# A change to a kernel

A Trainium2 kernel in raw Bass. Each change is traced through the code before it is run; then its result is given, and at the end why.

## The inputs

From the reference program:

~~~python
D_MODEL = 1024
BATCH = 1
SEQ = 256
DEPTH = 2
GRID_W = 64
CTX_LEN = 256
N_HEADS = 8
Q_LORA = 256
KV_LORA = 128
QK_NOPE = 64
QK_ROPE = 32
V_HEAD = 64
ATT_WIDTH = N_HEADS * V_HEAD
ATT_SCALE = (QK_NOPE + QK_ROPE) ** -0.5
ROPE_BASE = 10000.0
Q_BLOCK = 128
FOURIER_WIDTH = 256
POOL_WINDOWS = (2, 4, 8, 16)
POOL_GROUP = 64
POOL_WIDTH = POOL_GROUP * len(POOL_WINDOWS)
N_BRANCH = 3
IN_WIDTH = Q_LORA + KV_LORA + QK_ROPE + FOURIER_WIDTH + POOL_WIDTH + N_BRANCH * D_MODEL
SPLITS = (Q_LORA, Q_LORA + KV_LORA, Q_LORA + KV_LORA + QK_ROPE,
          Q_LORA + KV_LORA + QK_ROPE + FOURIER_WIDTH,
          Q_LORA + KV_LORA + QK_ROPE + FOURIER_WIDTH + POOL_WIDTH)
PEER_HEADS = 8
N_KEYS = 128
N_EXPERTS = N_KEYS * N_KEYS
PEER_QDIM = 256
PEER_TOPK = 16
TOKEN_BLOCK = 128
EPS = 1e-6
N_A_LAYERS = DEPTH // 2
N_B_LAYERS = DEPTH - N_A_LAYERS
D_FF = ((8 * D_MODEL // 3) + 127) // 128 * 128
CONV_WIDTH = 31
HEAD_DIM = 128
N_HEADS_2 = D_MODEL // HEAD_DIM
def setup_inputs(seed=0):
    out = dict(first_inputs(seed))
    for name, value in second_inputs(seed + 1).items():
        if name != "x":
            out[name + "_2"] = value
    return out
def setup_inputs(seed=0):
    import zlib
    import numpy as np
    out = dict(_drawn_inputs(seed))
    spreads = {}
    factors = {'norm1_g': 4.396,
     'norm2_g': 3.109,
     'b_gate': 8.0,
     'q_norm_g': 8.0,
     'kv_norm_g': 8.0,
     'pool_scale': 5.797,
     'ffn_norm_post_2': 3.587,
     'mix_norm_pre_2': 2.995,
     'mix_norm_post_2': 2.841,
     'kv_norm_2': 4.578}
    for name, (base, spread) in spreads.items():
        noise = np.random.default_rng([zlib.crc32(name.encode()), seed]).standard_normal(out[name].shape)
        drawn = base * np.exp(spread * noise) if base else spread * noise
        out[name] = __import__('jax').numpy.asarray(drawn.astype(out[name].dtype))
    for name, factor in factors.items():
        out[name] = (out[name] * factor).astype(out[name].dtype)
    return out
~~~

## The kernel

This version passes the check below. Parts that the changes do not touch are left out, as marked.

~~~python
from contextlib import ExitStack
import numpy as np
import concourse.bass as bass
from concourse import mybir
P = 128
D = 1024
KT = D // P
TOK = 256
TT = TOK // P
EPS = 1e-6
H = 8
NOPE, ROPE, VH = 64, 32, 64
# ... lines 13 to 15 left out
WA = QLORA + KVLORA + ROPE
# ... lines 17 to 22 left out
GROUPS = P // GROUP
# ... lines 24 to 33 left out
GELU_A = 0.044715
RUNS = {"c0": (1, 0), "x0": (0, 0), "x1": (0, 1), "c1": (1, 1)}
GATHERS = [(r, t) for r in ("x0", "c0", "x1") for t in range(TT)]
GATHER_NO = {g: n for n, g in enumerate(GATHERS)}
JOINED = (1, 2, 3, 5)
SUM_AT = 6
# ... lines 40 to 53 stand in the diff
RANKS = [(0, 8, 1, 9, 2, 3, 10, 4, 5, 6, 7, 11), (0, 1, 2, 3, 8, 4, 5, 6, 7, 9)]
def set_mark(t, n):
    return len(SETS[0]) * t + n + 1
def scoring(r):
    return [[("take", r)], [("pq", r, 0)], [("pq", r, 1)], [("pq", r, 2)], routes(r, 0, (0, 8))]
def begin(r, slots):
    slots[0] += [("pq", r, 3), ("pq", r, 4)] + routes(r, 0, (1,))
    slots[1] += [("pq", r, 5)] + routes(r, 0, (9,)) + [("pq", r, c) for c in (6, 7, 8)]
    ranks = routes(r, 0, RANKS[0][4:])
    for n, take in ((2, 1), (3, 1), (4, 2), (5, 2), (6, 2), (7, 1), (8, 1), (9, 1), (10, 1), (11, 1), (12, 2), (13, 1)):
        slots[n] += ranks[0:take]
        ranks = ranks[take:]
    assert not ranks
def during(r, slots):
    out = []
    for t in range(TT):
        n, mine = 0, slots[t * 2 * GROUPS:(t + 1) * 2 * GROUPS]
        while n < GROUPS:
# ... lines 72 to 75 left out
            out.append(("gather", r, t, n, m, mine[2 * n], mine[2 * n + 1]))
            n = m
        if (r, t) == ("x1", 0):
            out.append(("fb", r, t))
        out.append(("fin", r, t))
    return out
def beside_x0():
    slots = [[] for _ in range(2 * TT * GROUPS)]
    def place(n, st, step=1):
        for i, s in enumerate(st):
# ... lines 86 to 99 stand in the diff
    while at < 64:
        take = 2 if at % 2 == 0 else 1
        slots[at] += ranks[0:take]
        ranks = ranks[take:]
        at += 1
    return slots, ranks
def beside_c0(late):
    slots = [[] for _ in range(2 * TT * GROUPS)]
    def place(n, st, step=1):
        for i, s in enumerate(st):
            slots[n + i * step].extend(s if isinstance(s, list) else [s])
    place(0, late)
    at = len(late)
    for n, st in enumerate(routes("c0", 1, RANKS[1])):
# ... lines 114 to 122 stand in the diff
def beside_x1():
    slots = [[] for _ in range(2 * TT * GROUPS)]
    begin("x1", slots)
    for n, st in enumerate(routes("x1", 1, RANKS[1][0:5])):
        slots[14 + n + n // 2].append(st)
    for n, st in enumerate(routes("x1", 1, RANKS[1][5:])):
        slots[32 + n + n // 2].append(st)
    for n, st in enumerate([("final", 0), ("pre", "f0", 0), ("hT2", "f0", 0), ("fb", "x1", 1)] + [("upper",), ("lower",)] * AHEAD):
        slots[48 + 2 * n].append(st)
    return slots
def flat(pieces):
    return [st for p in pieces for st in p]
def interleave(a, b):
    out, k = [], 0
    for n, st in enumerate(a):
        out.append(st)
        while k < (n + 1) * len(b) // len(a):
            out.append(b[k])
            k += 1
    return out
def mods(l, ccs):
    return [("mod", l, cc) for cc in ccs]
# ... lines 145 to 151 stand in the diff
    mix = [fine[n] + fine[n + 1] for n in range(0, 20, 2)] + fine[20:]
    o += flat([x + y for x, y in zip(mix, m)] + scoring("x0"))
    assert len(mix) == len(m)
    slots, late = beside_x0()
    o += during("x0", slots) + during("c0", beside_c0(late))
    k = keys_stages("c1")
    o += k + flat(heads("x1") + mixing("x1") + scoring("x1"))
    return o + during("x1", beside_x1()) + [("final", 1)]
# ... lines 160 to 171 left out
BLOCKS = ["f0", "cv", "f1", "f2", "at", "f3"]
def block_stages(tag):
    return {"f": [("gu", tag), ("dn", tag)], "c": [("cin",), ("ln",), ("cout",)], "a": [("qkv",), ("moba",), ("ao",)]}[tag[0]]
def seam(tag, then):
    if not tag:
        return [("pre", then, 1), ("hT2", then, 1)]
    if not then:
        return [("post", tag, t) for t in range(TT)]
    return [("post", tag, 0), ("pre", then, 0), ("upper",), ("post", tag, 1), ("hT2", then, 0), ("pre", then, 1), ("hT2", then, 1), ("lower",)]
# ... lines 181 to 184 left out
NORMS = [("final", 0), ("pre", "f0", 0), ("final", 1)] + [st for st in ORDER2 if st[0] in ("pre", "post")]
SS2_AT = {st: 2 * n for n, st in enumerate(NORMS)}
X2_AT = {st: 2 * n for n, st in enumerate([st for st in NORMS if st[0] != "pre"])}
H2_AT, _h = {}, 0
for _st in NORMS:
    if _st[0] == "pre":
        H2_AT[_st] = _h
        _h += 4 if _st[1] == "at" else 2
def x2_before(tag, t):
    n = BLOCKS.index(tag)
    return X2_AT["post", BLOCKS[n - 1], t] if n else X2_AT["final", t]
# ... lines 196 to 210 left out
MARKS = {
    "h": (2, ["c0", "x0", "x1", "c1"]),
    "ckn": (2, ["c0", "x0", "x1", "c1"]),
    "krr": (2, ["c0", "x0", "x1", "c1"]),
    "cqn": (2, ["x0", "c0", "x1"]),
    "qr": (2, ["x0", "x1"]),
    "nmax": (16, ["x0", "c0", "x1"]),
    "pn": (16, ["x0", "c0", "x1"]),
    "mixT": (4, ["x0", "c0", "x1"]),
    "resid": (4, ["x0", "c0", "x1"]),
    "mixBC": (4, ["x1"]),
    "topd": (6, ["x0", "c0", "x1"]),
    "route": (6, ["x0", "c0", "x1"]),
    "fin": (2, ["x0", "c0", "x1"]),
    "ss": (4, ["c0", "x0", "x1", "c1"]),
    "kvss": (2, ["c0", "x0", "x1", "c1"]),
    "qss": (2, ["x0", "c0", "x1"]),
    "tope": (6, ["x0", "c0", "x1"]),
}
def mark_base(name, run):
    per, runs = MARKS[name]
    return per * runs.index(run)
def chunks_of(st):
# ... lines 234 to 240 stand in the diff
        return [("wA", (l, st[2]), 4 * WA)]
    if name == "kv":
        return [("wukv", (l,), D)] if st[2] == 2 else []
    if name == "zF":
        return [("wZ", (l, st[2]), SLOT_W)]
    if name == "four":
# ... lines 247 to 249 left out
    if name == "gate":
# ... lines 251 to 253 left out
    if name == "ybc":
        return [("wO", (l, st[2], slice(None), slice(SLOT_W // 2, SLOT_W)), SLOT_W // 2)]
    if name == "gpre":
# ... lines 257 to 266 left out
    for st in STAGES:
# ... lines 268 to 270 left out
def chunk_slots(count):
    wide, slots, last, used = first_chunks(), [], {}, {}
    for n in range(count):
        s = n % (SLOTS + ROW_SLOTS) if n < wide else min(range(SLOTS), key=lambda m: last[m])
        slots.append((s, used.get(s, 0), last.get(s)))
        last[s], used[s] = n, used.get(s, 0) + 1
    return slots
def build(nc, A, out):
# ... lines 279 to 291 left out
    with ctx:
        x = [sb("x_in", [P, TT, D]), sb("x_ctx", [P, TT, D])]
        h = [sb("h_in", [P, TT, D]), sb("h_ctx", [P, TT, D])]
        hT = sb("hT", [P, KT, TOK])
# ... lines 296 to 298 left out
        amul, junk = keysT[:, 0:D], keysT[:, D:2 * D]
        mb = sb("mb", [P, D])
        wring = sb("wring", [P, SLOTS, SLOT_W])
        rows = sb("rows", [P, GROUP, D])
        zA = [sb("zA_in", [P, TT, WA]), sb("zA_ctx", [P, TT, WA])]
# ... lines 304 to 318 left out
        ss = sb("ss", [P, 8])
# ... lines 320 to 338 left out
        at = [0]
# ... lines 340 to 346 left out
        at[0] = 2 * 1536
        sg = part(3 * 512).rearrange("p (j n) -> p j n", j=3)
        mtmp = part(512)
        at[0] = 0
        mixT = part(KT * TOK).rearrange("p (k n) -> p k n", k=KT)
        at[0] = 3072 + 2048
# ... lines 353 to 358 left out
        at[0] = 3072 + 2048
# ... lines 360 to 364 left out
        at[0] = 0
# ... lines 366 to 372 left out
        fa, fb, ia, ib = (part(P) for _ in range(4))
# ... lines 374 to 399 left out
        at[0] = 0
# ... lines 401 to 403 left out
        at[0] = 0
# ... lines 405 to 419 left out
        at[0] = KT * TOK
# ... lines 421 to 442 left out
        mark = {n: sem(n) for n in MARKS}
# ... lines 444 to 469 left out
        slots = chunk_slots(len(plan))
# ... lines 471 to 473 left out
        def at_mark(eng, name, run, n):
            eng.wait_ge(mark[name], mark_base(name, run) + n)
# ... lines 476 to 480 left out
        def release(ins, key):
            ins.then_inc(bank_free[job_bank[key]], 1)
        def taken(eng, run, banks):
            for b in banks:
                eng.wait_ge(bank_free[b], taken_at[run if run == "x1" else "x0", b])
        def norm_mark(run, k, n):
            firsts = {"c0": 0, "x0": 1, "x1": 4, "c1": 5}
            return (firsts[run] if k == 0 else {"x0": 2, "c0": 3, "x1": 6}[run]) * 2 + n
# ... lines 489 to 507 left out
        def _(pe):
# ... lines 509 to 528 left out
            def chunk():
                n = chunk_no[0]
                chunk_no[0] += 1
                s, no, _ = slots[n]
# ... lines 533 to 537 left out
            def bcast(key, run, j, half):
                s, l = RUNS[run]
                cc = 2 * j + half
                at_evac(pe, ("mod", l, cc))
# ... lines 542 to 546 left out
            def mod(l, cc):
# ... lines 548 to 557 left out
                        qd = 32 * n
                        last = pe.matmul(ps[qd:qd + 2, UPB, :], cvec[:, k, :], w[:, n * 512:(n + 1) * 512],
                                         start=(k == 0), stop=(k == KT - 1), tile_position=(0, qd))
                ended(last, ("mod", l, a, pair))
                if pair == 3:
                    for n in range(4):
# ... lines 564 to 572 stand in the diff
            def hT_(run, k):
                s = RUNS[run][0]
                hT_now[0] = (run, k)
                for a in range(2):
                    for t in range(TT):
                        if k == 2:
                            pass
                        elif t == 0:
                            pe.wait_ge(mark["h"], norm_mark(run, k, a + 1))
                        else:
                            at_evac(pe, ("bh", run, k, a))
                        b = job(("hT", run, k, t, a))
                        for j in range(4):
                            last = pe.transpose(b[:, j * P:(j + 1) * P], h[s][:, t, (4 * a + j) * P:(4 * a + j + 1) * P], ident[:, :])
                        ended(last, ("hT", run, k, t, a))
            def hT_ready():
                for t in range(TT):
                    for a in range(2):
                        at_evac(pe, ("hT", *hT_now[0], t, a))
# ... lines 592 to 603 left out
            def zA_(run, c):
                hT_ready()
                token_major([("zA", run, t) for t in range(TT)], hT, WA, c)
            def kv(run, step):
# ... lines 608 to 613 left out
                elif step == 2:
                    w = chunk()
                    at_evac(pe, ("ckT", run))
                    for t in range(TT):
                        for half in range(2):
                            key = ("kv", run, t, half)
# ... lines 620 to 631 left out
            def zF(run, c):
# ... lines 633 to 635 left out
            def four(run, step):
# ... lines 637 to 673 left out
            def q_(run, step):
# ... lines 675 to 705 left out
            def att(run, i):
# ... lines 707 to 751 left out
            def gpre(run, dp, j):
# ... lines 753 to 761 left out
            def gate(run, dp, part_):
# ... lines 763 to 784 left out
            def ybc(run, dp):
# ... lines 786 to 789 left out
            def out_(run, half, c):
# ... lines 791 to 794 left out
            def pq(run, c):
                if c == 0:
                    hT_ready()
                if c == 1:
                    pe.wait_ge(ld_keys, 16 * (["x0", "c0", "x1"].index(run) + 1))
# ... lines 800 to 866 left out
            def fb(run, t):
# ... lines 868 to 897 left out
            def hT2(tag, t):
                for gi, src in enumerate([h[1], h[0]] if tag == "at" else [h[0]]):
                    for a in range(2):
                        key = ("hT2", tag, gi, t, a)
                        b = job2(key)
                        pe.wait_ge(h2m, H2_AT["pre", tag, t] + 2 * gi + a + 1)
# ... lines 904 to 1051 left out
            def qkv():
                for name, gi in (("k2", 0), ("v2", 0), ("q2", 1)):
                    hT2_ready("at", gi)
                    src = (hkT_2, hT_2)[gi]
                    if name == "v2":
                        token_major2("at", src, "v2")
# ... lines 1058 to 1072 left out
            def moba():
                for t in range(TT):
                    for half in range(2):
                        at_evac(pe, ("v2", "at", t, half))
# ... lines 1077 to 1090 left out
                    ended(last, ("pT2", hh))
                    if hh:
                        weighted(hh - 1)
                weighted(H2 - 1)
            def ao():
                for hh in range(H2):
# ... lines 1097 to 1103 stand in the diff
                    if name in program:
                        program[name](*args)
            run_stages(ORDER + ORDER2)
            assert chunk_no[0] == len(plan) == len(chunk_done)
            assert chunk2_no[0] == len(plan_2) == len(chunk2_done)
        @block.scalar
        def _(act):
# ... lines 1111 to 1115 left out
            def copy(dst, src, key, scale=None):
                release(act.activation(dst, src, ACT.Copy) if scale is None else act.activation(dst, src, ACT.Copy, scale=scale), key)
            def squares(src, n, scratch):
                return act.activation(scratch, src, ACT.Square, accum_out=ss[:, n:n + 1])
            def start():
                act.wait_ge(ld_const, 16 * 7)
                act.activation(cth[:, :, :], cvec[:, :, :], ACT.Tanh, scale=0.5).then_inc(silu_t, 1)
            def norm(run, k):
                s = RUNS[run][0]
                if k:
                    at_mark(act, "resid", run, 4)
                elif RUNS[run][1] == 0:
                    act.wait_ge((ld_x, ld_c)[s], 16)
                else:
                    at_mark(act, "fin", ("x0", "c0")[s], 2)
                for t in range(TT):
                    squares(x[s][:, t, :], t, h[s][:, t, :]).then_inc(mark["ss"], 1)
            def hT_(run, k):
                s = RUNS[run][0]
                for a in range(2):
                    for t in range(TT):
                        key = ("hT", run, k, t, a)
                        b = at_mm(act, key)
                        copy(hT[:, 4 * a:4 * a + 4, t * P:(t + 1) * P], b.rearrange("p (j n) -> p j n", j=4), key)
            def zA_(run, c):
                if c == 0:
                    return
                s = RUNS[run][0]
                for t in range(TT):
                    key = ("zA", run, t)
                    b = at_mm(act, key)
                    copy(zA[s][:, t, :], b[:, 0:WA], key)
            def kv(run, step):
                s, l = RUNS[run]
                if step == 0:
                    for t in range(TT):
                        at_evac(act, ("zA", run, t))
                        squares(zA[s][:, t, QLORA:QLORA + KVLORA], 2 + t, ckn[:, t, :]).then_inc(mark["kvss"], 1)
# ... lines 1154 to 1173 left out
            def zF(run, c):
# ... lines 1175 to 1177 left out
            def four(run, step):
# ... lines 1179 to 1187 left out
                for pair in range(2):
                    last = act.activation(ypT[:, pair * TOK:(pair + 1) * TOK], b[:, pair * TOK:(pair + 1) * TOK], ACT.Copy,
                                          scale=vecs[:, 29 * l + 3 + pair:29 * l + 4 + pair])
                release(last, ("G", run))
            def q_(run, step):
                s, l = RUNS[run]
                if step == 0:
                    for t in range(TT):
                        squares(zA[s][:, t, 0:QLORA], 4 + t, cqn[:, t, :]).then_inc(mark["qss"], 1)
# ... lines 1197 to 1212 left out
            def att(run, i):
# ... lines 1214 to 1243 left out
            def gpre(run, dp, j):
# ... lines 1245 to 1255 left out
            def gate(run, dp, part_):
# ... lines 1257 to 1260 left out
            def out_(run, half, c):
# ... lines 1262 to 1272 left out
            def route(run, t, k, part_):
                if k >= 8 and part_ == 0:
                    hs = slice(*SETS[t][k - 8])
                    at_mark(act, "topd", run, set_mark(t, k - 8))
                    act.activation(te[:, hs, :], te[:, hs, :], ACT.Exp).then_inc(mark["tope"], 1)
            def tokens(G):
# ... lines 1279 to 1283 left out
                act.wait_ge(mark["h"], norm_mark(run, 1, 2))
                for half in range(2):
                    at_evac(act, ("bh", run, 1, half))
                for half in range(2):
                    cols = slice(half * 512, (half + 1) * 512)
                    act.activation(h_ps[:, cols], h[RUNS[run][0]][:, t, cols], ACT.Copy).then_inc(h_copied, 1)
            def take(run):
                tokens(GATHER_NO[run, 0])
            def gather(run, t, n0, n1, beside_a, beside_b):
                G = GATHER_NO[run, t]
                def diags(g):
# ... lines 1295 to 1297 left out
                    for j in range(GROUP):
                        if not (G == 0 and is_group(g, 0)):
                            act.wait_ge(upp_done, 8 * g + (P * G - GROUP + j + 1))
                        act.activation(quad_w[:, j, :], quad_id, ACT.Copy, scale=act_moved[:, j:j + 1]).then_inc(diag_ready, 1)
                def tanh(g):
                    act.wait_ge(gelu_in, g + (GROUPS * G + 1))
                    act.activation(th8[:, :], g2[:, :], ACT.Tanh, scale=GELU_C).then_inc(gelu_th, 1)
# ... lines 1305 to 1316 left out
            def fb(run, t):
# ... lines 1318 to 1328 left out
            def final(t):
# ... lines 1330 to 1335 left out
            def pre(tag, t):
# ... lines 1337 to 1340 left out
            def upper(n=1):
# ... lines 1342 to 1350 left out
            def hT2(tag, t):
# ... lines 1352 to 1355 left out
            def gu(tag):
                m0, r0, n0 = gu_base[tag]
                with act.Fori(0, TURNS) as i:
                    for j in range(TURN):
# ... lines 1360 to 1363 left out
                        act.activation(fth[:, j, :], ps[:, b, 0:TOK], ACT.Tanh, scale=0.5).then_inc(gate_th, 1)
                split_no[0] += TURN * TURNS
                for j in range(FT - TURN * TURNS):
                    upper()
                    act.activation(fth[:, j, :], at_mm(act, ("gu", tag, j))[:, 0:TOK], ACT.Tanh, scale=0.5).then_inc(gate_th, 1)
# ... lines 1369 to 1378 left out
            def cin():
                act.wait_ge(conv_h, 1)
                def weights(n0, n1):
                    for k in range(n0, n1):
# ... lines 1383 to 1387 left out
                        act.activation(diag[:, k % DIAGS, :], ident[:, :], ACT.Copy, scale=vec2[:, w:w + 1]).then_inc(tap_ready, 1)
                for c in range(8):
# ... lines 1390 to 1394 left out
                    act.activation(ctmp[:, c % 2, :], b[:, TOK:2 * TOK], ACT.Tanh, bias=vec2[:, 8 + c:9 + c], scale=0.5).then_inc(conv_th, 1)
# ... lines 1396 to 1405 left out
            def ln():
# ... lines 1407 to 1410 left out
                for c in range(8):
                    act.wait_ge(ln_d, 3 + c // 4)
                    act.activation(uth[:, c, :], uc[:, c, :], ACT.Tanh, bias=vec2[:, 280 + c:281 + c], scale=vec2[:, 272 + c:273 + c]).then_inc(ln_t, 1)
# ... lines 1414 to 1448 left out
            program = {"pre": pre, "hT2": hT2, "gu": gu, "dn": dn, "cout": cout, "ao": ao, "post": post, "cin": cin, "ln": ln, "qkv": qkv, "moba": moba,
                       "start": start, "norm": norm, "hT": hT_, "zA": zA_, "kv": kv, "zF": zF, "four": four, "q": q_, "att": att,
                       "gate": gate, "gpre": gpre, "out": out_, "pq": pq, "take": take, "route": route, "gather": gather, "fb": fb, "fin": fin, "final": final, "upper": upper}
# ... lines 1452 to 1457 left out
        def _(dve):
# ... lines 1459 to 1463 left out
            def rsqrt(dst, src, n, width):
                var, t, y = nwt[:, 0:n], nwt[:, 2:2 + n], nwi[:, 2:2 + n].bitcast(f32)
                v(dve.tensor_scalar(var, src, 1.0 / width, EPS, ALU.mult, ALU.add))
                v(dve.tensor_single_scalar(nwi[:, 0:n], var.bitcast(i32), 1, ALU.logical_shift_right))
                v(dve.tensor_scalar(nwi[:, 2:2 + n], nwi[:, 0:n], -1.0, 1597463007.0, ALU.mult, ALU.add))
                for i in range(NEWTON):
                    v(dve.scalar_tensor_tensor(t, y, -0.5, y, ALU.mult, ALU.mult))
                    v(dve.tensor_tensor(t, t, var, ALU.mult))
                    v(dve.scalar_tensor_tensor(dst if i == NEWTON - 1 else y, t, 1.5, y, ALU.add, ALU.mult))
            tails = [0]
            def tail_rsqrt(at_, t, width, factor=1.0):
                c = factor / width
                dve.wait_ge(ss2, SS2_AT[at_] + 1)
                v(dve.tensor_scalar(nwt[:, 4 + t:5 + t], ss[:, 2 * t:2 * t + 1], c, factor * EPS, ALU.mult, ALU.add))
                dve.wait_ge(ss2, SS2_AT[at_] + 2)
                dve.scalar_tensor_tensor(nwt[:, 6 + t:7 + t], ss[:, 2 * t + 1:2 * t + 2], c, nwt[:, 4 + t:5 + t], ALU.mult, ALU.add).then_inc(var_ready, 1)
                tails[0] += 1
            def first_rsqrt(at_):
                dve.wait_ge(ss2, SS2_AT[at_] + 2)
                v(dve.tensor_tensor(nwt[:, 4:5], ss[:, 0:1], ss[:, 1:2], ALU.add))
                rsqrt(ss[:, 6:7], nwt[:, 4:5], 1, D)
# ... lines 1485 to 1490 left out
            def mod(l, cc):
# ... lines 1492 to 1495 left out
                for c in range(cc - 3, cc + 1):
                    key = ("mod", l, c)
                    b = at_mm(dve, key)
                    qd, a = 32 * (c % 4), c // 4
                    m = mrows[l][qd:qd + 2, a, :]
                    ins = dve.tensor_tensor(m, m, b[qd:qd + 2, :], ALU.add)
                    if c == cc:
                        release(ins, key)
# ... lines 1504 to 1513 stand in the diff
                    cols = slice(half * 512, (half + 1) * 512)
# ... lines 1515 to 1520 stand in the diff
                    ins = dve.scalar_tensor_tensor(h[s][:, t, :], x[s][:, t, :], ss[:, 6 + t:7 + t], amul[:, :], ALU.mult, ALU.mult)
                    if t == TT - 1:
                        ins.then_inc(gain_used, 1)
                        dve.wait_ge(gain_used, gains[0])
                    else:
                        v(ins)
                for half in range(2):
                    cols = slice(half * 512, (half + 1) * 512)
                    key = ("bh", run, k, half)
                    b = at_mm(dve, key)
                    dve.tensor_tensor(h[s][:, 0, cols], h[s][:, 0, cols], b, ALU.add).then_inc(mark["h"], 1)
                    release(dve.tensor_tensor(h[s][:, 1, cols], h[s][:, 1, cols], b, ALU.add), key)
            def rotate(src, dst, t, heads, signal):
                cs = rope[:, t, 0:16].rearrange("p (r e) -> p r e", r=2).unsqueeze(1).broadcast_to([P, heads, 2, 8])
                sn = rope[:, t, 16:32].rearrange("p (r e) -> p r e", r=2).unsqueeze(1).broadcast_to([P, heads, 2, 8])
                s5 = src.rearrange("p h (r two e) -> p h r two e", r=2, two=2)
                d5 = dst.rearrange("p h (r two e) -> p h r two e", r=2, two=2)
                t4 = [rtmp[:, n, 0:heads * 16].rearrange("p (h r e) -> p h r e", h=heads, r=2) for n in range(4)]
# ... lines 1539 to 1544 left out
            def kv(run, step):
                if step:
                    return
                s = RUNS[run][0]
                at_mark(dve, "kvss", run, 2)
                rsqrt(ss[:, 6:8], ss[:, 2:4], 2, KVLORA)
                for t in range(TT):
                    dve.tensor_scalar(ckn[:, t, :], zA[s][:, t, QLORA:QLORA + KVLORA], ss[:, 6 + t:7 + t], None, ALU.mult).then_inc(mark["ckn"], 1)
                for t in range(TT):
                    kr = zA[s][:, t, QLORA + KVLORA:WA].unsqueeze(1)
# ... lines 1555 to 1557 left out
                    dve.tensor_copy(kd[:, :, NOPE:QK], kr.broadcast_to([P, H, ROPE])).then_inc(mark["krr"], 1)
            def q_(run, step):
                s = RUNS[run][0]
                if step == 0:
                    at_mark(dve, "qss", run, 2)
                    rsqrt(ss[:, 6:8], ss[:, 4:6], 2, QLORA)
                    for t in range(TT):
                        dve.tensor_scalar(cqn[:, t, :], zA[s][:, t, 0:QLORA], ss[:, 6 + t:7 + t], None, ALU.mult).then_inc(mark["cqn"], 1)
                elif step == 2 and s == 0:
                    for t in range(TT):
# ... lines 1568 to 1570 left out
                        rotate(qv, qv, t, H, lambda ins: ins.then_inc(mark["qr"], 1))
                        at_mark(dve, "qr", run, t + 1)
            def att(run, i):
# ... lines 1574 to 1576 left out
                if nk == 2:
                    b = at_mm(dve, ("s", run, i)).rearrange("p (t n) -> p t n", t=TT)
                    c = 2 * (i % 2)
                    dve.tensor_reduce(nmax[:, c:c + 2], b, axis=AX.X, op=ALU.max, negate=True).then_inc(mark["nmax"], 2)
                for t in range(TT if nk == 4 else 0):
                    key = ("s", run, i, t)
                    c = 2 * (i % 2) + t
                    dve.tensor_reduce(nmax[:, c:c + 1], at_mm(dve, key)[:, 0:nk * P], axis=AX.X, op=ALU.max, negate=True).then_inc(mark["nmax"], 1)
                for t in range(TT):
# ... lines 1586 to 1592 left out
                    dve.tensor_scalar(pp, pp, rinv[:, c:c + 1], None, ALU.mult).then_inc(mark["pn"], 1)
            def gate(run, dp, part_):
                if part_ < 3:
                    return
                if run == "x1":
# ... lines 1598 to 1600 left out
                    release(dve.scalar_tensor_tensor(m, pair_of(gate_at(run, dp, 0)), 1.0, pair_of(at_mm(dve, key)), ALU.add, ALU.mult), key)
                    at_evac(dve, key)
                    dve.tensor_tensor(m, m, pair_of(gate_at(run, dp, 1)), ALU.add).then_inc(mark["mixT"], 1)
                    return
                for j in range(3):
# ... lines 1606 to 1610 left out
                    release(dve.scalar_tensor_tensor(tmp if j else m, pair_of(gate_at(run, dp, j)), 1.0, b, ALU.add, ALU.mult), key)
# ... lines 1612 to 1614 left out
                    elif j == 2:
                        dve.tensor_tensor(m, m, tmp, ALU.add).then_inc(mark["mixT"], 1)
            def ybc(run, dp):
                kept = pair_of(gate_at(run, dp, 1))
                tmp = pair_of(zA[0].rearrange("p t n -> p (t n)")[:, 0:512])
                for j in (1, 2):
                    key = ("y", run, dp, j)
                    at_evac(dve, ("g", run, dp, j))
                    release(dve.scalar_tensor_tensor(kept if j == 1 else tmp, pair_of(gate_at(run, dp, j)), 1.0, pair_of(at_mm(dve, key)),
# ... lines 1624 to 1626 left out
                dve.tensor_tensor(kept, kept, tmp, ALU.add).then_inc(mark["mixBC"], 1)
                at_mark(dve, "mixBC", run, no)
            def out_(run, half, c):
                if c == 0:
                    return
                s = RUNS[run][0]
                cols = slice(half * 512, (half + 1) * 512)
                at_evac(dve, ("bm", run, half))
# ... lines 1635 to 1643 stand in the diff
                v(dve.match_replace(src, val[:, 0:8], src, NEG))
                v(dve.max(val[:, 8:16], src))
                v(dve.max_index(ind[:, 8:16], val[:, 8:16], src))
            def moved_rows(t, of, l, cols):
                for i in range(QUADS):
# ... lines 1649 to 1652 left out
            def route(run, t, k, part_):
                l = RUNS[run][1]
# ... lines 1655 to 1668 left out
                if part_ == 0:
# ... lines 1670 to 1674 left out
                    dve.tensor_copy(fb[:, cols], pa[:, cols]).then_inc(mark["topd"], 1)
# ... lines 1676 to 1679 left out
                for which, f, i_ in ((0, fa, ia), (1, fb, ib))[part_:part_ + 1]:
# ... lines 1681 to 1691 left out
                dve.tensor_tensor(gates[t][:, cols].rearrange("p (h k) -> p h k", k=TOP), te[:, hs, :],
                                  tsum[:, hs].unsqueeze(2).broadcast_to([P, heads_, TOP]), ALU.mult).then_inc(mark["route"], 1)
                at_mark(dve, "route", run, no)
            def gather(run, t, n0, n1, beside_a, beside_b):
                s = RUNS[run][0]
# ... lines 1697 to 1739 left out
            def weighted_sum(half):
                if half == 0:
                    return dve.tensor_tensor(mb[:, 0:512], ps[:, UPB, :], mb[:, 0:512], ALU.mult)
                for at_ in (0, 2 * QUAD):
                    here, there = slice(at_, at_ + 2 * QUAD), slice(2 * QUAD - at_, 4 * QUAD - at_)
                    ins = dve.tensor_tensor(mb[here, 512:D], ps[there, UPB + 1, :], mb[here, 512:D], ALU.mult)
# ... lines 1746 to 1753 left out
            def residual(run, t):
                s = RUNS[run][0]
                dve.wait_ge(sum_read, GATHER_NO[run, t] + 1)
                dve.tensor_tensor(x[s][:, t, :], x[s][:, t, :], mb[:, :], ALU.add).then_inc(mark["fin"], 1)
                at_mark(dve, "fin", run, t + 1)
            def fin(run, t):
# ... lines 1760 to 1763 left out
                if run == "x1" and t == TT - 1:
# ... lines 1765 to 1767 left out
                    for half in range(2):
                        cols = slice(half * 512, (half + 1) * 512)
                        v(weighted_sum(half))
                        dve.tensor_tensor(x[s][:, t, cols], x[s][:, t, cols], mb[:, cols], ALU.add).then_inc((fin_half, mark["fin"])[half], 1)
# ... lines 1772 to 1778 left out
            def final(t):
# ... lines 1780 to 1786 left out
                for half in range(2):
                    cols = slice(half * 512, (half + 1) * 512)
                    dve.scalar_tensor_tensor(x[0][:, t, cols], x[0][:, t, cols], ss[:, 6 + t:7 + t], gain[:, cols], ALU.mult, ALU.mult).then_inc(x2, 1)
            def pre(tag, t):
# ... lines 1791 to 1803 left out
                for dst, g in sets:
                    for half in range(2):
                        cols = slice(half * 512, (half + 1) * 512)
                        dve.scalar_tensor_tensor(dst[:, t, cols], x[0][:, t, cols], ss[:, 6 + t:7 + t], g[:, cols], ALU.mult, ALU.mult).then_inc(h2m, 1)
                dve.wait_ge(h2m, H2_AT["pre", tag, t] + 2 * len(sets))
# ... lines 1809 to 1811 left out
            def lower(n=1):
# ... lines 1813 to 1822 left out
            def hT2(tag, t):
# ... lines 1824 to 1874 left out
            def post(tag, t):
# ... lines 1876 to 1890 left out
                for half in range(2):
                    cols = slice(half * 512, (half + 1) * 512)
                    dve.scalar_tensor_tensor(x[0][:, t, cols], h[1][:, t, cols], ss[:, 6 + t:7 + t], x[0][:, t, cols], ALU.mult, ALU.add).then_inc(x2, 1)
            def cin():
                dve.wait_ge(ld_vec2, 16 * 2)
                v(dve.memset(upad[:, :, 0:PAD], 0.0))
                dve.memset(ones, 1.0 / D).then_inc(ones_set, 1)
# ... lines 1898 to 1900 left out
                def tap(c, j):
                    w = vec2[:, 16 + j * 8 + c:17 + j * 8 + c]
                    if j:
                        dve.wait_ge(dve_step, at_[c])
                        ins = dve.scalar_tensor_tensor(uc[:, c, :], upad[:, c, j:j + TOK], w, uc[:, c, :], ALU.mult, ALU.add)
# ... lines 1906 to 1953 left out
            def biased(hh):
# ... lines 1955 to 1960 left out
                for t in range(TT):
                    own[0] += 1
                    at_.append(own[0])
# ... lines 1964 to 1970 left out
            def moba():
                def lower_out(hh):
                    key = ("pv2", hh)
                    dve.wait_ge(att2_hi, hh + 1)
                    release(dve.tensor_tensor(attT_2[1][:, hh, :], at_mm(dve, key)[:, 0:TOK], attT_2[0][:, hh, :].bitcast(f32), ALU.subtract), key)
                for hh in range(H2):
# ... lines 1977 to 1979 left out
                    for t in range(TT):
# ... lines 1981 to 1983 left out
                        at_.append(own[0])
# ... lines 1985 to 1987 left out
                        dve.wait_ge(dve_step, at_[t])
                        pp = p2[:, hh % 4, t, :]
                        dve.tensor_scalar(pp, pp, rinv[:, c:c + 1], None, ALU.mult).then_inc(p2_ready, 1)
                    if hh >= 2:
                        lower_out(hh - 2)
# ... lines 1993 to 1999 stand in the diff
                    if name in program:
                        program[name](*args)
            run_stages(ORDER + ORDER2)
        @block.sync
        def _(sp):
# ... lines 2005 to 2010 left out
            def chunks(k):
                for _ in range(k):
                    c = n[0]
                    n[0] += 1
                    s, _, before = slots[c]
# ... lines 2016 to 2019 left out
            def load_gain(vec):
# ... lines 2021 to 2023 left out
                sp.dma_start(gain[:, :], vec.unsqueeze(0).broadcast_to([P, D])).then_inc(ld_gain, 16)
            def per_stage(name, *args):
                if name in ("kv", "q"):
                    return int(args[1] == 2)
                return {"mod": 2, "zA": 1, "zF": 1, "four": 2 - args[-1] if name == "four" else 0, "gate": 1, "gpre": 1, "ybc": 1, "out": 1}.get(name, int(name == "pq" and args[1] < 8))
# ... lines 2029 to 2035 stand in the diff
                        load_gain(A["final_g"])
                elif name == "pq" and args[1] == 0:
                    prev = {"x0": None, "c0": "x0", "x1": "c0"}[args[0]]
                    if prev:
                        sp.wait_ge(mm_done, mm_at["sc", prev, 7])
                    chunks(1)
                    sp.wait_ge(gain_used, gains[0])
                    sp.dma_start(keysT[:, :], A["keysT"][RUNS[args[0]][1]]).then_inc(ld_keys, 16)
                else:
                    chunks(per_stage(name, *args))
                if name == "mod" and args == [0, 3]:
                    sp.dma_start(x[0][:, :, :], A["x"].rearrange("(t p) d -> p t d", p=P)).then_inc(ld_x, 16)
            n2, stage_at = [0], 0
            def slot2_free(c):
                if c >= SLOTS2:
                    sp.wait_ge(mm_done, chunk2_done[c - SLOTS2])
                elif c < SLOTS:
                    last = max(m for m in range(len(plan)) if slots[m][0] == c)
# ... lines 2054 to 2063 left out
            def pre_gain(n):
                if n < len(BLOCKS):
                    tag = BLOCKS[n]
                    sp.wait_ge(pre_used, n) if n > 1 else sp.wait_ge(x2, X2_AT["final", 1] + 2)
                    src = A["ffn_pre"][int(tag[1])] if tag[0] == "f" else A["mix_pre"][0] if tag == "cv" else A["kv_norm"]
                    sp.dma_start(gain[:, :], src.unsqueeze(0).broadcast_to([P, D])).then_inc(pre_in, 16)
                    if tag == "at":
                        sp.dma_start(second_gain, A["mix_pre"][1].unsqueeze(0).broadcast_to([P, D])).then_inc(second_in, 16)
            def post_gain(n):
# ... lines 2073 to 2078 left out
                sp.dma_start(mb[:, :], src.unsqueeze(0).broadcast_to([P, D])).then_inc(post_in, 16)
            chunks2_to(SLOTS)
            sp.wait_ge(mm_done, mm_at["hT", "c1", 0, 1, 1])
            sp.dma_start(first_gain, A["ffn_pre"][0].unsqueeze(0).broadcast_to([P, D])).then_inc(first_in, 16)
# ... lines 2083 to 2123 left out
        def _(pool):
            copies = [0]
            def gather(run, t):
                G = GATHER_NO[run, t]
                if G == 0:
                    pool.wait_ge(mm_done, max(chunk_done[n] for n in range(len(plan)) if slots[n][0] >= SLOTS))
# ... lines 2130 to 2195 left out
            for n, norm in enumerate(NORMS[2:]):
                t = norm[-1]
                pool.wait_ge(var_ready, n + 1)
                pool.tensor_tensor(ss[:, 6 + t:7 + t], nwt[:, 6 + t:7 + t], minus_half[:, 0:1], ALU.pow).then_inc(rs_ready, 1)
# ... lines 2200 to 2216 left out
    half = ROPE // 2
# ... lines 2218 to 2232 left out
    cols = lambda v: v.reshape(-1, P).T
# ... lines 2234 to 2285 left out
~~~

## The check

Each version is built for the chip and then run in the instruction-level simulator with its race detector on. The run must end, and the outputs must be finite and agree with the reference within bounds. A version can fail by a data race, a semaphore race, a deadlock, NaN or inf, wrong values, a read of memory that it has not written, or a refusal by the build. The simulator fills memory that was never written with NaN and refuses most reads of bytes that still belong to an earlier tile.

## Change 1, to the kernel above

~~~diff
--- before.py
+++ after.py
@@ -40,14 +40,14 @@
 QUAD = 32
 QUADS = P // QUAD
 def keys_stages(r):
-    return [("norm", r, 0), ("hT", r, 0), ("zA", r, 0), ("zA", r, 1)] + [("kv", r, k) for k in range(4)]
+    return [("scale", r, 0), ("norm", r, 0), ("hT", r, 0), ("zA", r, 0), ("zA", r, 1)] + [("kv", r, k) for k in range(4)]
 def branches(r):
     return [[("zF", r, 0)], [("zF", r, 1)], [("four", r, 0), ("q", r, 0)], [("four", r, 1), ("q", r, 1)], [("q", r, 2)], [("q", r, 3)]]
 def heads(r):
     return [[("att", r, i)] for i in range(H + 2)]
 def mixing(r):
     gates_ = [[("gate", r, dp, part)] for dp in range(4) for part in (range(4) if r != "x1" else (3,))]
-    return gates_ + [[("out", r, half, c)] for half in range(2) for c in range(2)] + [[("norm", r, 1)], [("hT", r, 1)]]
+    return gates_ + [[("out", r, half, c)] for half in range(2) for c in range(2)] + [[("scale", r, 1), ("norm", r, 1)], [("hT", r, 1)]]
 def routes(r, t, ks):
     return [("route", r, t, k, part) for k in ks for part in range(2)]
 SETS = [[(0, 1), (1, 2), (2, 4), (4, 8)], [(0, 4), (4, 8)]]
@@ -86,14 +86,15 @@
             slots[n + i * step].extend(s if isinstance(s, list) else [s])
     begin("x0", slots)
     for n, st in enumerate(routes("x0", 1, RANKS[1])):
-        slots[14 + n // 2].append(st)
+        slots[14 + n // 2 + (n > 5)].append(st)
     slots[2].append(("hT", "c0", 2))
     early = [("gpre", "c0", dp, j) for dp in range(4) for j in range(3)]
     place(2, early[0:9], 2)
-    place(26, branches("c0"))
-    place(32, heads("c0"))
+    slots[24].append(("scale", "c0", 1))
+    place(25, branches("c0"))
+    place(31, heads("c0"))
     place(32, early[9:], 2)
-    place(42, [("gate", "c0", dp, 3) for dp in range(4)] + [("out", "c0", half, c) for half in range(2) for c in range(2)])
+    place(41, [("gate", "c0", dp, 3) for dp in range(4)] + [("out", "c0", half, c) for half in range(2) for c in range(2)])
     place(50, [("norm", "c0", 1), ("hT", "c0", 1)] + [("pq", "c0", c) for c in range(9)])
     ranks = routes("c0", 0, RANKS[0])
     at = 55
@@ -114,9 +115,11 @@
         slots[at + n - (n + 1) // 5].append(st)
     at += 16
     k = keys_stages("x1")
-    place(3, k[0:4] + [("gpre", "x1", dp, j) for dp in range(3) for j in (1, 2)], 2)
+    slots[2].append(k[0])
+    slots[4].append(k[1])
+    place(5, k[2:5] + [("gpre", "x1", dp, j) for dp in range(3) for j in (1, 2)], 2)
     assert at < 30
-    place(at, [k[4:6]] + k[6:])
+    place(at, [k[5:7]] + k[7:])
     place(32, branches("x1") + [("gpre", "x1", dp, 0) for dp in range(3)], 2)
     place(50, [("ybc", "x1", 0), ("ybc", "x1", 1), ("gpre", "x1", 3, 1), ("gpre", "x1", 3, 2), ("ybc", "x1", 3), ("ybc", "x1", 2), ("gpre", "x1", 3, 0)], 2)
     return slots
@@ -145,7 +148,7 @@
 def order():
     o = [("start",)] + mods(0, range(4))
     x = branches("x0")
-    units = [[st] for st in keys_stages("c0") + keys_stages("x0")] + [x[0] + x[1], x[2] + x[3]] + x[4:] + heads("x0")
+    units = [[st] if st[0] != "norm" else [("scale", *st[1:]), st] for r in ("c0", "x0") for st in keys_stages(r)[1:]] + [x[0] + x[1], x[2] + x[3]] + x[4:] + heads("x0")
     o += flat(interleave(units, [[st] for st in mods(0, range(4, 12))]))
     m = [[st] for st in mods(1, range(12))]
     fine = mixing("x0")
@@ -234,7 +237,7 @@
     name = st[0]
     if name == "mod":
         return [("wmod", (st[1], 2 * st[2] + n), SLOT_W) for n in range(2)]
-    if name in ("start", "final", "pre", "hT2", "fb", "upper", "lower"):
+    if name in ("start", "final", "pre", "hT2", "fb", "upper", "lower", "scale"):
         return []
     l = RUNS[st[1]][1]
     if name == "zA":
@@ -564,9 +567,10 @@
                         key = ("mod", l, 4 * a + n)
                         mm_at[key], job_bank[key], job_use[key] = count[0], UPB, uses[UPB]
                 chunk_end(2)
-            def norm(run, k):
+            def scale(run, k):
                 for half in range(2):
                     bcast(("bs", run, k, half), run, 1 + 3 * k, half)
+            def norm(run, k):
                 for half in range(2):
                     bcast(("bh", run, k, half), run, 3 * k, half)
             hT_now = [None]
@@ -1097,7 +1101,7 @@
                     at_evac(pe, ("pv2", hh))
                 by_tile("at", attT_2)()
             program = {"hT2": hT2, "gu": gu, "dn": dn, "cin": cin, "ln": ln, "cout": cout, "qkv": qkv, "moba": moba, "ao": ao,
-                       "start": start, "mod": mod, "norm": norm, "hT": hT_, "zA": zA_, "kv": kv, "zF": zF, "four": four, "q": q_, "att": att,
+                       "start": start, "mod": mod, "scale": scale, "norm": norm, "hT": hT_, "zA": zA_, "kv": kv, "zF": zF, "four": four, "q": q_, "att": att,
                        "gate": gate, "gpre": gpre, "ybc": ybc, "out": out_, "pq": pq, "take": take, "gather": gather, "fb": fb, "fin": fin}
             def run_stages(stages):
                 for name, *args in stages:
@@ -1504,10 +1508,7 @@
                     else:
                         v(ins)
             gains = [0]
-            def norm(run, k):
-                s = RUNS[run][0]
-                dve.wait_ge(mark["ss"], norm_mark(run, k, 2))
-                rsqrt(ss[:, 6:8], ss[:, 0:2], 2, D)
+            def scale(run, k):
                 gains[0] += 1
                 dve.wait_ge(ld_gain, 16 * gains[0])
                 for half in range(2):
@@ -1515,6 +1516,10 @@
                     key = ("bs", run, k, half)
                     b = at_mm(dve, key)
                     release(dve.scalar_tensor_tensor(amul[:, cols], b, 1.0, gain[:, cols], ALU.add, ALU.mult), key)
+            def norm(run, k):
+                s = RUNS[run][0]
+                dve.wait_ge(mark["ss"], norm_mark(run, k, 2))
+                rsqrt(ss[:, 6:8], ss[:, 0:2], 2, D)
                 for half in range(2):
                     at_evac(dve, ("bs", run, k, half))
                 for t in range(TT):
@@ -1635,9 +1640,9 @@
                 for t in range(TT):
                     key = ("o", run, half, t)
                     b = at_mm(dve, key)
-                    release(dve.tensor_tensor(amul[:, t * 512:(t + 1) * 512], b, mb[:, cols], ALU.mult), key)
+                    release(dve.tensor_tensor(junk[:, t * 512:(t + 1) * 512], b, mb[:, cols], ALU.mult), key)
                     at_evac(dve, key)
-                    dve.tensor_tensor(x[s][:, t, cols], x[s][:, t, cols], amul[:, t * 512:(t + 1) * 512], ALU.add).then_inc(mark["resid"], 1)
+                    dve.tensor_tensor(x[s][:, t, cols], x[s][:, t, cols], junk[:, t * 512:(t + 1) * 512], ALU.add).then_inc(mark["resid"], 1)
             def top16(val, ind, src):
                 v(dve.max(val[:, 0:8], src))
                 dve.max_index(ind[:, 0:8], val[:, 0:8], src)
@@ -1993,7 +1998,7 @@
                 lower_out(H2 - 2)
                 lower_out(H2 - 1)
             program = {"pre": pre, "hT2": hT2, "gu": gu, "dn": dn, "cout": cout, "qkv": qkv, "ao": ao, "post": post, "cin": cin, "ln": ln, "moba": moba,
-                       "start": start, "mod": mod, "norm": norm, "kv": kv, "q": q_, "att": att, "gate": gate, "ybc": ybc, "out": out_, "route": route,
+                       "start": start, "mod": mod, "scale": scale, "norm": norm, "kv": kv, "q": q_, "att": att, "gate": gate, "ybc": ybc, "out": out_, "route": route,
                        "gather": gather, "fin": fin, "final": final, "lower": lower}
             def run_stages(stages):
                 for name, *args in stages:
@@ -2029,7 +2034,7 @@
             for name, *args in STAGES:
                 if name == "mod" and args == [1, 0]:
                     sp.dma_start(mrows[1][:, :, :], A["bmod"][1]).then_inc(ld_mrow, 16)
-                if name == "norm":
+                if name == "scale":
                     load_gain(A["norm2_g" if args[1] else "norm1_g"][RUNS[args[0]][1]])
                 elif name == "final":
                     if args[0] == 0:
~~~

### Trace

1. Hunks in diff order.
- `keys_stages`: a new `scale` stage before `norm`, so nine entries instead of eight.
- `mixing`: its norm entry becomes `[scale, norm]`.
- `beside_x0`: x0's second-tile routes shift by one slot from n=6; `scale c0 1` goes in slot 24; branches, heads, gates and outs move one slot earlier.
- `beside_c0`: `scale x1 0` in slot 2, norm in slot 4, hT and zA from slot 5; the `k` indices shift.
- `order`: each norm unit becomes `[scale, norm]`.
- `chunks_of`: `scale` returns `[]`.
- PE: `bs` broadcasts go to `scale`, `bh` stay in `norm`; program entry added.
- DVE: `amul` is built in `scale` (`ld_gain`, `gains`); rsqrt and h stay in `norm`; program entry added.
- DVE `out_`: scratch moves from `amul` to `junk`.
- SP: `load_gain` is keyed on `scale`.

2. List arithmetic. `keys_stages(r)` is scale, norm, hT, zA0, zA1, kv0..kv3, indices 0..8. In `beside_c0`, k[0] goes to slot 2, k[1] to 4, k[2:5] (hT, zA0, zA1) to 5, 7, 9, then six gpre from 11 to 21. k[5:7] is kv0 with kv1, and k[7:] is kv2, kv3. No stage is lost or doubled. In `order`, `keys_stages(r)[1:]` drops the leading scale and the norm unit puts it back, so there are still eight units per run. `mixing("x0")` has 16+4+2 = 22 entries; `mix` has 10+2 = 12, equal to `len(m)`, so the assert holds. The c1 use takes all nine in order.

3. Dispatch. Does any engine trip over the new name? PE and DVE have `scale` in `program`; both dispatch with `if name in program`. ACT has no entry, as it has none for `mod` or `ybc`, which are already in the order; its dispatch line is left out. On SP, `norm` now falls to `else`, where `per_stage("norm", ...)` takes the default `int(name == "pq" and ...)` = 0, so no chunk is loaded. `scale` loads the gain and no chunk. The plan and the SP count agree.

4. Gain counts. `gains[0] += 1` now sits in DVE `scale`, and `dve.wait_ge(gain_used, gains[0])` in `norm`. The sequence of pairs is c0 0, x0 0, x0 1, c0 1, x1 0, c1 0, x1 1. No second scale falls between a scale and its norm: c0 1 spans slots 24 to 50 of the x0 gather, and x1 0 spans slots 2 to 4 of the c0 gather. So c0 1 sees count 4 in both halves and x1 0 sees 5. The order also matches `norm_mark`, whose positions are 0, 1, 2, 3, 4, 5, 6.

5. Can SP and DVE block one another? SP's gain load for c0 1 comes at slot 24; its body is left out, but any wait on the previous `gain_used` concerns norm x0 1, which precedes the gather. At `pq c0 0` (slot 52) SP waits for `mm_at["sc", "x0", 7]` and for `gain_used` at the loaded count, 4. Norm c0 1 at slot 50 gives that without needing anything SP issues later. For x1 0 the load comes in the next gather, after that norm. No cycle appears.

6. `amul` is `keysT[:, 0:D]`. Does `scale c0 1` at slot 24 overwrite x0's keys while PE reads them? x0's pq 8 is in slot 1, and the wait key `("sc", prev, 7)` names the key matmuls. PE issues `bs c0 1` much later. DVE `scale` does `b = at_mm(dve, key)` before writing. The Trainium skill's page on TensorE states that matmuls start and complete in program order, so the wait on the later matmul covers the earlier scores. The keys' DMA is covered too, since PE waited on `ld_keys` before reading.

7. The same question for `scale x1 0` at slot 2 of the c0 gather. `place(50, [norm, hT] + pq 0..8)` puts pq c0 8 at slot 60 of the x0 gather, before `during("c0", ...)`. PE's `bs x1 0` is again behind it, and the same `at_mm` orders the write.

8. `amul` stays live from slot 24 to slot 50. Who writes it between? Outs of c0 lie at 45 to 48, and the former scratch writes to `amul[:, t * 512:...]` would have destroyed it; they now go to `junk`, `keysT[:, D:2 * D]`, disjoint columns. Fin x0 0 falls in between; its printed part writes `mb`. Bodies with `tmp` in `gate` and part of `fin` are left out, so another use cannot be excluded there, but none is printed. The keysT reload at slot 52 waits for `gain_used`, hence for norm's last read of `amul`.

9. `junk` in `out_`. A write at t=0 puts 512 columns at 0, t=1 at 512, inside 1024. WAR against PE's key reads closes through `at_mm(dve, ("o", ...))`, later on PE than any earlier `sc`. RAW closes by `at_evac(dve, key)` before the add. Is the next keysT DMA behind the last read of `junk`? The add increments `resid`; ACT's norm waits for `resid` 4, increments `ss`, DVE's norm waits for that, then `gain_used` releases SP. Closed. Other readers of `junk` are not printed; the gather runs while keysT holds keys, at slots 0 and 52 on, so steady scratch use there would conflict already.

10. PSUM jobs. `bs` jobs now precede `bh` by 26 slots for c0. DVE releases `bs` in `scale`, so the banks are not held. `at_evac(dve, ("bs", ...))` in `norm` asks for a count that only grows, and gives the RAW on `amul`. PE and DVE walk the same stage order. `bcast` waits on `("mod", 0, 8)` and 9, added in before the x0 gather; for key scales cc is 2 and 3, inside `mods(0, range(4))`. Both added operands, a PSUM read plus SBUF `gain`, are the old instruction unchanged.

11. Slot shifts. Routes x0 1: n=0..5 in slots 14..16, n=6..19 in 18..24, still before slot 32. In slot 24 they are appended before `scale`. Branches c0 are 25..30, heads 31..40, gates 41..44, outs 45..48, norm 50. Chunk-carrying stages keep their relative order (early gpre to 18, branches, gpre dp 3 at 32, 34, 36, gates), so `plan` keeps its sequence. Head 0 now lies before fin x0 0 rather than after it.

12. Is there a new race from branches directly behind routes? Routes end at 24 and zF starts at 25, formerly 23 and 26. A race would need ACT's zF copy not to be ordered by waits behind DVE's route of slot 24. That matters only if their buffers overlap in the arena; lines 366 to 419 and the zF body are left out. The printed lines show no overlap, though several `at[0] = 0` resets make one possible.

13. `ss[:, 6:8]` is also used by `kv` and `q_`; rsqrt stays inside `norm` directly before its reads, so moving only the gain multiply leaves those values intact.

14. Weighing: no certain fault is found. The riskiest new access is the early `amul` write at slot 24, closed against PE by `b = at_mm(dve, key)` and against `out_` by the move to `junk`. The residual doubt is a data race or clobber through aliases in left-out lines, from the one-slot shifts or other uses of `junk`. The forecast is a pass.

Verdict before the run: it passes the check (chance of passing: 75 in 100).

### Result

The version passed the check. It also gave the right result on a Trainium2 chip.

## Why change 1 passed

A near version deadlocked:

~~~text
DeadlockException: Deadlock detected!
simulate(): machine quiescent with 11 timeline(s) still parked — deadlock:
  Core 0: DVE waits for ACT, ACT waits for DVE.
  The program has branches, so an instruction said to be still to come may never run.
  Core 0: DVE is stuck at I-16597 (TensorReduce, kernel.py:1695): tope (Sem125) is 5 and must be >= 6. ACT I-11807 (Activation, kernel.py:1281) would add 1, but ACT is stuck at it; 12 more instructions would add to it.
[cut]
~~~

From that version to this one:

~~~diff
--- before.py
+++ after.py
@@ -87,5 +87,5 @@
     begin("x0", slots)
     for n, st in enumerate(routes("x0", 1, RANKS[1])):
-        slots[14 + n // 2 + (n > 5) - (n > 18)].append(st)
+        slots[14 + n // 2 + (n > 5)].append(st)
     slots[2].append(("hT", "c0", 2))
     early = [("gpre", "c0", dp, j) for dp in range(4) for j in range(3)]
~~~

The place easiest to break is the slot of tile 1's routing stages beside x0. `routes` lists parts 0 and 1 of each k as neighbours, n even then odd. `slots[14 + n // 2 + (n > 5)].append(st)` gives both parts one slot, because the step falls between pairs (5 and 6). For k = 9, n = 18 and 19 both land in slot 24, part 0 first.

The near version subtracts `(n > 18)`. Part 0 stays in 24 and part 1 moves to 23, ahead of it. On DVE, part 0 issues the copy with `.then_inc(mark["topd"], 1)`. ACT's part 0 does `at_mark(act, "topd", run, set_mark(t, k - 8))`, then the Exp that increments `tope`. DVE then meets part 1 first and waits for a `tope` that needs the `topd` of its own later part 0. The message agrees: DVE stuck at a TensorReduce, `tope` 5, needing 6, with ACT's Activation stuck. `set_mark(1, 1)` is 4 + 1 + 1 = 6, and `mark_base` for x0 is 0.

The deciding rule, from the code and message: an engine waits in program order, so the stage that releases a partner must precede the stage that waits for it. DVE's `tope` wait line is left out; the message shows it.

The trace in hindsight. No step tested the risk that the near version shows. Step 11 placed the routes rightly (14..16, then 18..24) but checked only that they end before slot 32 and precede `scale` in slot 24, not that part 0 precedes part 1 or how `topd` and `tope` link DVE and ACT. Steps 4 to 10 carried the forecast through the gain counts and `amul`.

Step 10 is false in "for key scales cc is 2 and 3, inside `mods(0, range(4))`": x1 and c1 are layer 1, so theirs come from `mods(1, range(12))`, placed before the x0 gather.

Steps 3, 5, 8, 9, 11 and 12 leaned on left-out lines. The pass settles the doubts of steps 12 and 14 about the slot shifts and `junk` for this version.

To carry over. When stages are moved between slots by a formula, compute the slot of both parts of each pair, and check on every engine that the part whose increment leads to a semaphore still comes before the part that waits for it.
